# A change to a kernel

A Trainium2 kernel in Tile. Each change is traced through the code before it is run; then its result is given, and at the end why.

## The inputs

From the reference program:

~~~python
D_MODEL = 1024
BATCH = 1
SEQ = 512
DEPTH = 2
RW_HEADS = 8
RW_HEAD = 64
RW_DIM = RW_HEADS * RW_HEAD
RW_LORA_W = 64
RW_LORA_A = 64
RW_LORA_G = 128
RW_SPLITS = [RW_DIM, 2 * RW_DIM, 3 * RW_DIM, 3 * RW_DIM + RW_LORA_W,
             3 * RW_DIM + RW_LORA_W + RW_LORA_A]
SG_GROUPS = 4
SG_CHUNK = 128
SG_GROUP_DIM = 128
SG_DIM = SG_GROUPS * SG_GROUP_DIM
AB_SHIFT_DIM = 3 * RW_DIM + RW_LORA_W + RW_LORA_A + RW_LORA_G
AB_IN_DIM = AB_SHIFT_DIM + 2 * SG_DIM
AB_MIX_DIM = RW_DIM + SG_DIM
MLA_HEADS = 16
MLA_Q_RANK = 256
MLA_KV_RANK = 256
MLA_NOPE = 64
MLA_ROPE = 32
MLA_V = 64
MLA_QK = MLA_NOPE + MLA_ROPE
MLA_IN_DIM = MLA_Q_RANK + MLA_KV_RANK + MLA_ROPE
MLA_MIX_DIM = MLA_HEADS * MLA_V
ROPE_THETA = 10000.0
Q_BLOCK = 128
MEM_LEN = 256
XA_HEADS = 4
XA_HEAD = D_MODEL // XA_HEADS
MOE_GROUPS = 4
MOE_PER_GROUP = 8
MOE_EXPERTS = MOE_GROUPS * MOE_PER_GROUP
MOE_TOPK = 2
MOE_FF = 512
MOE_BLOCK = 128
DN_ALPHA = (2 * DEPTH) ** 0.25
LN_EPS = 1e-5
RMS_EPS = 1e-6
~~~

The reference program's inputs, by name, type and shape:

~~~text
x: float32 [1, 512, 1024]
mem: float32 [1, 256, 1024]
ab_w_in: float32 [1, 1024, 2816]
ab_mu: float32 [1, 1792]
rw_w0: float32 [1, 512]
rw_w2: float32 [1, 64, 512]
rw_a0: float32 [1, 512]
rw_a2: float32 [1, 64, 512]
rw_g2: float32 [1, 128, 512]
rw_k_k: float32 [1, 512]
rw_k_a: float32 [1, 512]
rw_r_k: float32 [1, 8, 64]
rw_gn_g: float32 [1, 512]
rw_gn_b: float32 [1, 512]
sg_ln_g: float32 [1, 4, 128]
sg_ln_b: float32 [1, 4, 128]
sg_ws: float32 [1, 4, 128, 128]
sg_b: float32 [1, 4, 128]
ab_w_out: float32 [1, 1024, 1024]
mla_w_in: float32 [1, 1024, 544]
mla_q_norm: float32 [1, 256]
mla_kv_norm: float32 [1, 256]
mla_wq_b: float32 [1, 256, 1536]
mla_wkv_b: float32 [1, 256, 2048]
mla_w_out: float32 [1, 1024, 1024]
ln1_g: float32 [2, 1024]
ln1_b: float32 [2, 1024]
xa_wq: float32 [2, 1024, 1024]
xa_wkv: float32 [2, 1024, 2048]
xa_wo: float32 [2, 1024, 1024]
ln2_g: float32 [2, 1024]
ln2_b: float32 [2, 1024]
moe_w_group: float32 [2, 1024, 4]
moe_b_group: float32 [2, 4]
moe_w_expert: float32 [2, 1024, 32]
moe_b_expert: float32 [2, 32]
moe_w_gate: float32 [2, 32, 1024, 512]
moe_w_up: float32 [2, 32, 1024, 512]
moe_w_down: float32 [2, 32, 512, 1024]
ln3_g: float32 [2, 1024]
ln3_b: float32 [2, 1024]
~~~

## The kernel

This version passes the check below. Parts that the changes do not touch are left out, as marked.

~~~python
import math
from contextlib import ExitStack, contextmanager
from itertools import islice
import numpy as np
import concourse.bass as bass
import concourse.tile as tile
from concourse import mybir
from concourse.bass import IndirectOffsetOnAxis
F32 = mybir.dt.float32
F32R = mybir.dt.float32r
BF16 = mybir.dt.bfloat16
I32 = mybir.dt.int32
# ... lines 13 to 18 left out
T = 512
NT = T // P
D = 1024
# ... lines 22 to 25 left out
SPAN = 1024
# ... lines 27 to 30 left out
class B:
    def __init__(self, nc, tc, A, out):
        self.nc, self.tc, self.A, self.out = nc, tc, A, out
        self.rings, self.nsplit = [], 4
# ... lines 35 to 50 left out
    def ring(self, st, name, n, at=0):
        p = self.pool(st, name, side="left")
        self.rings[at:at] = [(p, name, n)] * n
        st.callback(self.unring, name)
    def unring(self, name):
        self.rings = [r for r in self.rings if r[1] != name]
    def wtile(self, name="wc", dt=F32):
        p, tag, n = r = self.rings.pop(0)
        if n:
            self.rings.append(r)
        return p.tile([P, 2048], dt, name=name, tag=tag, bufs=n or 1)
    def same_tile(self, name):
        p, tag, n = self.rings[0]
        assert n == 1
        return p.tile([P, 2048], F32, name=name, tag=tag, bufs=1)
    def low(self):
        if isinstance(self.lo_eng, list):
            self.lo_eng.append(self.lo_eng.pop(0))
# ... lines 69 to 80 left out
    def gain(self, pool, n, l, tiles=(None, None)):
        return [self.bcast(pool, self.A[f"{n}_{x}"][l], D, f"ln{x}", t=t) for x, t in zip("gb", tiles)]
# ... lines 83 to 90 left out
    def rsqrt_steps(self, pool, v, n, eps, name, scale=1.0, op1=ALU.add):
# ... lines 92 to 104 left out
        for _ in range(3):
# ... lines 106 to 127 left out
    def layer_norm_steps(self, t, scale, g, b, share=256, src=None):
        V, S_, G_ = self.nc.vector, self.nc.scalar, self.nc.gpsimd
# ... lines 130 to 146 left out
def interleave(*gens):
    gens = [g if isinstance(g, tuple) else (g, 1) for g in gens]
    while gens:
        left = []
        for g, n in gens:
            try:
                for _ in range(n):
                    next(g)
                left.append((g, n))
            except StopIteration:
                pass
        gens = left
# ... lines 159 to 193 left out
def proj_cm(k, sp, w, c0, ncols, xh, xl, n, tag, consume, load=None):
    nc = k.nc
    cb = 0
    while cb * P < ncols:
# ... lines 198 to 212 left out
def proj_tm(k, sp, w, c0, xh, xl, ntok, tag, consume, by_token=False, order=(0, 1), fine=False):
    nc = k.nc
    pieces, ps = [], {}
    def mm(i, c, wh, wl):
        if i not in ps:
            ps[i] = k.psum(tag, name="ptm")
        for kk in range(2):
# ... lines 220 to 222 left out
            mm3(nc, ps[i], lh[:, j, s], ll[:, j, s], wh[:, kk, :], wl[:, kk, :], kc == order[0] * 4, kc == order[1] * 4 + 3)
    for half in order:
        raw = k.wchunk(w[half * 512:(half + 1) * 512, c0:c0 + 512].rearrange("(k p) n -> p k n", p=P),
                       (4, 512), name="wt")
        for q in range(2):
            wh, wl = wsplit(k, sp, raw[:, q * 2:q * 2 + 2, :], 2)
            if by_token:
                pieces.append((half * 2 + q, wh, wl))
# ... lines 231 to 242 left out
def run(gen):
    while True:
# ... lines 245 to 264 left out
def out_proj(k, pool, sp, w, yh, yl, gb, tags="ab", order=(0, 1), route=False, fine=False):
# ... lines 266 to 268 left out
    for half in range(2):
# ... lines 270 to 279 left out
        yield from proj_tm(k, sp, w, half * 512, yh, yl, NT, tags[half], consume, by_token=(half == 1), order=order, fine=fine)
def memory_keys(k, l, pool, place, mh, ml, tag):
# ... lines 282 to 284 left out
    def store(h):
        nc.scalar.dma_start(k.keys[l][:, h], t.pop(h).bitcast(F32))
# ... lines 287 to 297 left out
def memory_kv(k, l, place, sp, tag):
# ... lines 299 to 306 left out
    def store():
        while done:
            h, i, v = done.pop(0)
            for j in range(2):
                nc.sync.dma_start(k.vals[l][:, h:h + 2, j, i], v[j].bitcast(F32).rearrange("p (h d) -> p h d", h=2))
    for half in range(2):
        def consume(i, ps):
# ... lines 314 to 317 left out
            done.append((2 * half, i, v))
        yield from proj_tm(k, sp, A["xa_wkv"][l], D + half * 512, mh, ml, 2, tag, consume)
    store()
def early_keys(k, l, tag):
# ... lines 322 to 327 left out
    for b, _ in enumerate(memory_keys(k, l, None, lambda h: p.tile([P, D], F32R, name=f"kTe{h}", tag=f"last{h % 2}", bufs=1), mh, ml, tag)):
# ... lines 329 to 331 left out
def cross_attention(k, l, rs):
# ... lines 333 to 337 left out
    with ExitStack() as st:
# ... lines 339 to 354 left out
        with ExitStack() as s2:
# ... lines 356 to 371 left out
            def scores(h, i2):
# ... lines 373 to 379 left out
                V.tensor_reduce(mx, ps.rearrange("p (j m) -> p j m", j=2), axis=AX.X, op=ALU.min)
# ... lines 381 to 386 left out
            def values(h):
                pp = [k.psum("b", name=f"ppt{m}") for m in range(2)]
                for i2 in range(2):
                    e, sm = pe.pop((h, i2))
# ... lines 391 to 398 left out
                for m in range(2):
                    t = [pool.tile([P, T], F32R, name=f"pT{m}", tag=n, bufs=2) for n in ("ph", "pl")]
                    split(k, *t, pp[m], V)
                    pT.append(t)
# ... lines 403 to 433 left out
class Router:
    def __init__(self, k, rs, tmp, l, tag):
        self.k, self.tag, self.tmp = k, tag, tmp
        nc, A = k.nc, k.A
        self.p = p = k.pool(rs, f"hs{l}", side="left")
# ... lines 439 to 451 left out
        for n in range(EARLY):
            k.ring(rs, f"ring{l}{n}", 1, at=len(k.rings))
    def copy(self, i):
        return self.p.tile([P, KD, P], F32, name=f"hT{i}", tag=f"last{i % 2}", bufs=1)
# ... lines 456 to 485 left out
    def split(self, i):
        k = self.k
        if i == NT - 1:
            for j, t in enumerate((k.hhi, k.hlo)):
                t.append(self.p.tile([P, D], F32R, name=f"last{j}", tag=f"last{j}", bufs=1))
        k.nc.scalar.copy(k.hhi[i], k.h[:, i])
        k.nc.gpsimd.tensor_tensor(k.hlo[i], k.h[:, i], k.hhi[i].bitcast(F32), op=ALU.subtract)
    def logits(self, i):
        k, nc, V = self.k, self.k.nc, self.k.nc.vector
        pl = k.psum(self.tag, name="plog")
        hT = self.hT.pop(i)
# ... lines 497 to 521 left out
def cvec_layout(parts):
    cols, off = [], 0
    for name, v in parts:
# ... lines 525 to 527 left out
        cols.append(a)
# ... lines 529 to 532 left out
def mix_constants():
# ... lines 534 to 539 left out
    first = [np.tile((np.arange(T) % P != 0), (P, 1)), sel8.reshape(P, -1), p[:, None] <= p[None, :],
# ... lines 541 to 543 left out
    return [np.concatenate([np.asarray(a, np.float32) for a in x], 1) for x in (first, loop)]
MIXA, MIXB = mix_constants()
DECAY = math.exp(-0.5)
def mixer(k):
    nc, tc, A, c = k.nc, k.tc, k.A, k.cst
    V, S_, G_, E = nc.vector, nc.scalar, nc.gpsimd, nc.tensor
# ... lines 550 to 552 left out
    with ExitStack() as st:
# ... lines 554 to 556 left out
        KR = rw.tile([P, 4, 2, T], F32, name="KR")
# ... lines 558 to 568 left out
        with ExitStack() as s1:
# ... lines 570 to 588 left out
            def gates():
                for p in range(4):
                    for t, nm, r in ((vv[:, p], "w0", slice(0, 64)), (Bn[:, p], "a0", slice(64, 128))):
                        ps = k.psum("a", name="plora")
                        E.matmul(ps, wa2[r, p * P:(p + 1) * P], wa[r, :], start=True, stop=True)
                        last = S_.activation(t, ps, AF.Sigmoid, bias=col(nm, p))
                return last
# ... lines 596 to 630 left out
            last = gates()
# ... lines 632 to 634 left out
            for p in range(4):
                if p:
                    next(kgen)
                with tc.issue_after(last.ins):
# ... lines 639 to 641 left out
            def prep():
# ... lines 643 to 687 left out
                for i in range(1, 32):
                    V.tensor_tensor(prod[:, 0:i, 0:i], tr[:, 0:i, 0:i].rearrange("p j c -> p c j"),
                                    dd[:, None, 0:i, i].to_broadcast([P, i, i]), op=ALU.mult)
                    V.tensor_reduce(tr[:, i, 0:i], prod[:, 0:i, 0:i], axis=AX.X, op=ALU.add)
# ... lines 692 to 797 left out
            for n in (2, 2, 2, 2):
                next(fl)
                for _ in range(n):
                    next(pr)
            for _ in range(5):
                next(fl)
                for _ in range(4):
# ... lines 805 to 808 left out
        with ExitStack() as s2:
            k.keep_psums("mixl", a=4, b=4)
            k.ring(k.st, "ringB", 2)
            yp = k.pool(s2, "mxg", side="left")
# ... lines 813 to 823 left out
            def front(q):
                qs = chunk(q)
                F, VT = tl([8, 512], "F", 2), tl([512], "VT", 2)
                X0, X = tl([8, 128], "X0"), tl([8, 128], "X", 2)
                bv = tl([512], "bv", 2, tp)
                st_[q] = (F, VT, X, bv)
# ... lines 830 to 860 left out
                for n in range(2):
# ... lines 862 to 864 left out
                    (S_.copy, V.tensor_copy)[n](X[:, n * 4:n * 4 + 4], px.rearrange("p (u d) -> p u d", d=128))
                    yield
            def back(q):
                qs = chunk(q)
                F, VT, X, bv = st_[q]
                S0 = st_.get("S")
                Q, M = tl([4, 128], "Q", 2), tl([4, 64], "M", 2)
                for n in range(2):
                    pm = k.psum("b", name="pmq")
                    for w in range(2):
                        for j in range(2):
                            u = n * 4 + w * 2 + j
                            E.matmul(pm[64 * j:64 * j + 64, w * 192:w * 192 + 192], X[:, u, 64:128], F[:, u, 0:192], start=True, stop=True)
# ... lines 878 to 883 left out
                if q < NT - 1:
                    pn = k.psum("b", name="pn")
                    for p in range(4):
                        for j in range(2):
                            u, o = 2 * p + j, pn[64 * j:64 * j + 64, p * 64:p * 64 + 64]
                            E.matmul(o, F[:, u, 0:64], X[:, u, 0:64], start=(p == 0), stop=False, skip_group_check=True)
# ... lines 890 to 899 left out
                for p in range(4):
                    for j in range(2):
                        u, r = 2 * p + j, slice(64 * j, 64 * j + 64)
                        E.matmul(py[r, chunk(p)], X[:, u, 0:64], F[:, u, 64:192], start=(p == 0), stop=False, skip_group_check=True)
# ... lines 904 to 914 left out
            def tail(q):
                bv, yc = st_.pop(q)[3], st_.pop(("y", q))
# ... lines 917 to 945 left out
            op = out_proj(k, tp, sp, A["ab_w_out"], y, None, ln, tags="aa", order=(1, 0), fine=True)
            run(front(0))
            for q in range(NT - 1):
                gens = [back(q)]
                if q:
                    gens.append(tail(q - 1))
                gens.append((front(q + 1), 2))
# ... lines 953 to 959 left out
            def place(n, h=0):
                if n == "keys":
                    if not keys:
                        keys.append(rw.tile([P, 4096], F32R, name="mkeys", tag="KR", bufs=1))
# ... lines 964 to 988 left out
def mla(k):
# ... lines 990 to 992 left out
    with ExitStack() as st:
        k.keep_psums("mla", a=4, b=4)
        pool = k.pool(st, "mla")
        rt = pool.tile([P, ROPE.shape[1]], F32, name="rope")
        nc.gpsimd.dma_start(rt, A["rope"])
        qtab = [rt[:, 0:T], rt[:, T:2 * T]]
        cos = rt[:, 2 * T:2 * T + 128].rearrange("p (i c) -> p i c", i=NT)
        sin = rt[:, 2 * T + 128:2 * T + 256].rearrange("p (i c) -> p i c", i=NT)
        maskb = pool.tile([P, P], BF16, name="maskb")
        nc.gpsimd.tensor_copy(maskb, rt[:, 2 * T + 256:2 * T + 384])
# ... lines 1003 to 1011 left out
        def group_weights(hg):
# ... lines 1013 to 1015 left out
            for two, key in ((1, ("v", hg)), (0, hg)):
# ... lines 1017 to 1021 left out
                kvp[key] = hi, lo
        with ExitStack() as s1:
# ... lines 1024 to 1028 left out
            pp = [[k.psum("ab"[j], name="pin") for j in range(2)] for _ in range(NT)]
# ... lines 1030 to 1093 left out
        kE = [[None] * NB for _ in range(2)]
# ... lines 1095 to 1101 left out
        def group(hg):
            if ("v", hg) not in kvp:
                group_weights(hg)
            hi, lo = kvp.pop(("v", hg))
# ... lines 1106 to 1137 left out
        def scores(h, i):
# ... lines 1139 to 1144 left out
            V.tensor_reduce(mx, ps[:, :n], axis=AX.X, op=ALU.min)
# ... lines 1146 to 1154 left out
        def turn(h, i):
            n = (i + 1) * P
            pe, sm = pes.pop((h, i))
# ... lines 1158 to 1163 left out
        def values(h):
# ... lines 1165 to 1168 left out
            po, pT = pos[m], pTs.pop(h)
# ... lines 1170 to 1172 left out
            if j == 1:
                split(k, oh[:, m, :], ol[:, m, :], pos.pop(m))
        units = [(h, i) for h in range(NH) for i in range(NT)]
        prep(0)
        for n in range(len(units) + 5):
            if n < len(units):
                h, i = units[n]
                scores(h, i)
                if i == 1 and h + 1 < NH:
                    prep(h + 1)
            if 1 <= n < len(units) + 1:
                norm(*units[n - 1])
            if 3 <= n < len(units) + 3:
                turn(*units[n - 3])
            if 5 <= n and units[n - 5][1] == NT - 1:
                values(units[n - 5][0])
        s2.close()
        p3 = k.pool(st, "mla3")
        mm = pool.tile([P, 2, 2048], F32R, name="mm", tag="low")
        n = {"keys": 1024, "vh": 512, "vl": 512}
        mem = memory_kv(k, 1, lambda what, h=0: mm[:, int(what == "ml")] if what in ("mh", "ml")
                        else p3.tile([P, n[what]], F32R, name="m" + what, bufs=2), pool, "b")
        end_with(k, out_proj(k, pool, pool, A["mla_w_out"], oh, ol, k.gain(pool, "ln1", 1), tags="aa"), mem, 8, ExitStack())
def rope_tables():
    inv = (np.float32(10000.0) ** (-np.arange(16, dtype=np.float32) / np.float32(16))).astype(np.float32)
    ang = np.arange(T, dtype=np.float32)[:, None] * inv[None, :]
    cos, sin = np.cos(ang), np.sin(ang)
    c2 = np.concatenate([cos, cos], 1)
    s2 = np.concatenate([-sin, sin], 1)
    one = np.ones((T, 64), np.float32)
    even = np.concatenate([one, c2, s2], 1).T
    odd = np.concatenate([c2, s2, one], 1).T
    tm = [a.reshape(NT, P, 32).transpose(1, 0, 2).reshape(P, -1) for a in (c2, s2)]
    p = np.arange(P)
    mask = np.where(p[None, :] <= p[:, None], 0.0, BIG)
    scale = -(96 ** -0.5)
    return np.concatenate([even * scale, odd * scale] + tm + [mask], 1).astype(np.float32)
ROPE = rope_tables()
def mla_in_layout(w):
    return np.concatenate([w[:, :256], w[:, 512:528], w[:, 256:512], w[:, 528:]], -1)
def mla_wq_layout(w):
    w = w.reshape(256, 16, 96)
    nope, pe = w[:, :, :64], w[:, :, 64:]
    sw = np.concatenate([pe[:, :, 16:], pe[:, :, :16]], -1)
    out = np.empty((256, 16, 128), w.dtype)
    out[:, 0::2] = np.concatenate([nope, pe, sw], -1)[:, 0::2]
    out[:, 1::2] = np.concatenate([pe, sw, nope], -1)[:, 1::2]
    return out.reshape(256, 2048)
class WorkTiles:
    PLACES = {"wy": ("yh0", "yh1", "yl0", "yl1"), "wc": ("C",)}
    def __init__(self, k, pool):
        self.pool, self.views = pool, {}
        k.rings += [(pool, n, 0) for n in self.PLACES]
        self.early, self.late = self.scratch("xg", D), self.scratch("xT", D)
        self.get("G", F32R)
    def get(self, name, dt=F32, n=512):
        if name not in self.views:
            for place, names in self.PLACES.items():
                if name in names:
                    t = self.pool.tile([P, 2048], dt, name=place, tag=place, bufs=1)
                    self.views.update((x, t[:, j * 512:(j + 1) * 512]) for j, x in enumerate(names))
                    return self.views[name]
            self.views[name] = self.pool.tile([P, n], dt, name=name, tag=name, bufs=1)
        return self.views[name]
    def scratch(self, name, n):
        t, used = self.pool.tile([P, n], F32, name=name + "s", tag=name, bufs=1), [0]
        def make(shape, dt=F32):
            o, m = used[0], math.prod(shape)
            used[0] += m * mybir.dt.size(dt) // 4
            assert used[0] <= n
            v = t[:, o:used[0]]
            v = v if dt == F32 else v.bitcast(dt)
            if len(shape) == 1:
                return v
            d = "abc"[:len(shape)]
            return v.rearrange(f"p ({' '.join(d)}) -> p {' '.join(d)}", **dict(zip(d, shape)))
        return make
class ExpertWeights:
    def __init__(self, k, l):
        self.k, self.l = k, l
        todo = [(2 * pr + j, what, half) for pr in range(NE // 2) for what in "gud" for half in range(2) for j in range(2)]
        n = len(k.rings)
        self.todo = iter(todo[:7] + todo[8:10] + todo[12:n] + todo[7:8] + todo[10:12] + todo[n:])
        self.left = len(todo)
        self.ready, self.last = {}, []
        for _ in range(n):
            self.load()
    def load(self):
        k, A, l = self.k, self.k.A, self.l
        key = e, what, half = next(self.todo)
        self.left -= 1
        name = f"w{what}{l}_{e}_{half}"
        if what == "d":
            src = A["moe_w_down"][l, e, half * 256:(half + 1) * 256, :].rearrange("(k p) d -> p k d", p=P)
            if e < NE - 2 or half == 0:
                self.ready[key] = k.wchunk(src, (2, D), name=name)
                return
            self.ready[key] = k.wtile(name).rearrange("p (a b) -> p a b", a=2)
            self.last.append((self.ready[key], src))
            if len(self.last) == 2:
                for kk in range(2):
                    for t, x in self.last:
                        k.nc.sync.dma_start(t[:, kk], x[:, kk])
        else:
            w = A["moe_w_gate"] if what == "g" else A["moe_w_up"]
            src = w[l, e, half * 512:(half + 1) * 512, :].rearrange("(k p) f -> p k f", p=P)
            self.ready[key] = k.wchunk(src, (4, FF), name=name)
    def take(self, *key):
        if key not in self.ready:
            self.load()
        return self.ready.pop(key)
    def load_all(self):
        while self.left:
            self.load()
def routing(k, pool, keep, work, rt, l):
    nc, A, c = k.nc, k.A, k.cst
    h = k.h
    kept = ("tab", "key", "R", "o32", "val0", "val1")
    first = ("ge", "gr", "sel", "x0e", "x0r", "x1e", "x1r", "ohb", "tm")
    early, late, hot = work.early, work.late, work.scratch("hh", FF)
    def tl(shape, name, dt=F32):
        if name in kept or name in ("rhs0", "rhs1"):
            return (keep if name in kept else pool).tile([P] + list(shape), dt, name=name)
        return (early if name in first else late)(shape, dt)
    V = nc.vector
    L = k.router.L
    gl = L[:, :, 0:4]
    gm = tl([NT], "gm")
    V.tensor_reduce(gm, gl, axis=AX.X, op=ALU.max)
    gmb = gm[:, :, None].to_broadcast([P, NT, 4])
    def flat(t):
        return t.rearrange("p i n -> p (i n)")
    def firsts(x, mb, n, name):
        eq, run = tl([NT, n], name + "e"), tl([NT, n], name + "r")
        V.tensor_tensor(eq, x, mb, op=ALU.is_equal)
        V.tensor_tensor_scan(flat(run), c[f"two{n}"], flat(eq), 0.0, op0=ALU.mult, op1=ALU.add)
        return run
    lim = firsts(gl, gmb, 4, "g")
    V.tensor_scalar(lim, lim, 1.0, 2 * BIG, op0=ALU.is_equal, op1=ALU.mult)
    sel = tl([NT, 4, 8], "sel")
    V.scalar_tensor_tensor(sel, lim[:, :, :, None].to_broadcast([P, NT, 4, 8]), BIG,
                           L[:, :, 4:36].rearrange("p i (g e) -> p i g e", g=4), op0=ALU.subtract, op1=ALU.min)
    sel = sel.rearrange("p i g e -> p i (g e)")
    oo = tl([2, NT, NE], "o32")
    o32 = [oo[:, j] for j in range(2)]
    ohb = tl([NT, NE], "ohb", BF16)
    m = []
    for j in range(2):
        mj = tl([NT], f"m{j}")
        V.tensor_reduce(mj, sel, axis=AX.X, op=ALU.max)
        f = firsts(sel, mj[:, :, None].to_broadcast([P, NT, NE]), NE, f"x{j}")
        if j == 1:
            V.scalar_tensor_tensor(ohb, f, 1.0, o32[0], op0=ALU.is_equal, op1=ALU.add)
        V.tensor_scalar(o32[j], f, 1.0, None, op0=ALU.is_equal)
        if j == 0:
            V.scalar_tensor_tensor(sel, o32[0], -3 * BIG, sel, op0=ALU.mult, op1=ALU.add)
        m.append(mj)
    pr = k.psum("g", name="prank")
    nc.tensor.matmul(pr[:, :(NT + 1) * NE], c["oneb"], c["slotsb"], start=True, stop=False)
    nc.tensor.matmul(pr[:, :NT * NE], c["ltb"], flat(ohb), start=False, stop=False)
    for j in range(NT):
        nc.tensor.matmul(pr[:, (j + 1) * NE:(NT + 1) * NE], c["oneb"], ohb[:, j:j + 1].to_broadcast([P, NT - j, NE]),
                         start=False, stop=(j == NT - 1))
    p3 = pr[:, :(NT + 1) * NE].rearrange("p (i n) -> p i n", n=NE)
    key = tl([2, NT], "key")
    tm = tl([2, NT, NE], "tm")
    V.tensor_tensor(tm.rearrange("p j i n -> p j (i n)"), oo.rearrange("p j i n -> p j (i n)"),
                    pr[:, None, :NT * NE].to_broadcast([P, 2, NT * NE]), op=ALU.mult)
    V.tensor_reduce(key.rearrange("p j i -> p (j i)"), tm.rearrange("p j i n -> p (j i) n"), axis=AX.X, op=ALU.add)
    rt.update(key=key, o32=o32)
    yield
    R = tl([NT + 1, NE], "R")
    V.tensor_tensor(R[:, :NT], p3[:, :NT], c["slot"][:, None, :].to_broadcast([P, NT, NE]), op=ALU.subtract)
    V.tensor_copy(R[:, NT], p3[:, NT])
    rt.update(R=R)
    gs = tl([NT, 4], "gs")
    V.tensor_tensor(gs, gl, gmb, op=ALU.subtract)
    ge = tl([NT, 4], "gx")
    nc.scalar.activation(ge, gs, AF.Exp)
    pg = tl([NT], "pg")
    V.tensor_reduce(pg, ge, axis=AX.X, op=ALU.add)
    V.reciprocal(pg, pg)
    ex = tl([NT], "ex")
    V.tensor_tensor(ex, m[1], m[0], op=ALU.subtract)
    nc.scalar.activation(ex, ex, AF.Exp)
    vals = [tl([NT, 2], f"val{j}") for j in range(2)]
    for j in range(2):
        nc.scalar.copy(vals[j][:, :, 0], c["tokid"])
    gt = [v[:, :, 1] for v in vals]
    V.tensor_scalar(gt[0], ex, 1.0, None, op0=ALU.add)
    V.reciprocal(gt[0], gt[0])
    V.tensor_tensor(gt[0], gt[0], pg, op=ALU.mult)
    V.tensor_tensor(gt[1], gt[0], ex, op=ALU.mult)
    rowoh = hot([NT, P])
    ptb = k.psum("y", name="ptab")
    n = 0
    for j in range(2):
        poh = tl([NT, 16], f"poh{j}")
        V.tensor_reduce(poh, o32[j].rearrange("p i (a b) -> p i a b", b=2), axis=AX.X, op=ALU.add)
# ... lines 1372 to 1374 left out
        V.tensor_reduce(row, tp, axis=AX.X, op=ALU.add)
        V.scalar_tensor_tensor(row, row, -2.0 * SPAN, key[:, j], op0=ALU.mult, op1=ALU.add)
# ... lines 1377 to 1387 left out
    rt.update(tab=tab, vals=vals)
class ExpertRows:
    def __init__(self, k, pool, work, key, first, rows, tab, wts, col):
        self.k, self.pool, self.key, self.first_row, self.rows = k, pool, key, first, rows
        self.tab, self.wts, self.col = tab, wts, col
        self.work = work.get
        self.hidden = lambda: work.get("hh")
        self.ps = {}
    def select(self):
        k, pool, V = self.k, self.pool, self.k.nc.vector
        io, off = self.rows, self.key
        if self.first_row != 0.0:
            off = pool.tile([P, 2, NT], F32, name="koff", tag="koff", bufs=2)
            V.tensor_scalar(off, self.key, self.first_row, None, op0=ALU.subtract)
        self.G = G = self.work("G", F32R).rearrange("p (i n) -> p i n", n=P)
# ... lines 1403 to 1406 left out
    def scatter(self):
        k = self.k
        self.C = self.work("C", F32R)
# ... lines 1410 to 1412 left out
    def gather(self):
        k, nc = self.k, self.k.nc
        self.xg = self.pool.tile([P, D], F32, name="xg", tag="xg", bufs=1)
        for n in range(2):
            s = slice(n * 512, (n + 1) * 512)
            pg = k.psum("t", name="pg")
            for i in range(NT):
                for hv, last in ((k.hhi, False), (k.hlo, True)):
                    nc.tensor.matmul(pg, self.G[:, i, :], hv[i][:, s], start=(i == 0 and not last), stop=(i == NT - 1 and last))
            r = nc.scalar.copy(self.xg[:, s], pg)
        return r
    def turn(self):
        k, nc = self.k, self.k.nc
        self.xT = self.work("xT", n=D).rearrange("p (i n) -> p i n", n=P)
# ... lines 1427 to 1432 left out
    def first(self, what):
        k, nc, col = self.k, self.k.nc, self.col
        M = P // col
        self.ps[what] = ps = k.psum("g", name="p" + what)
        for half in range(2):
            w = [self.wts(j, what, half) for j in range(col)]
            for kk in range(4):
                for j in range(col):
                    nc.tensor.matmul(ps[j * M:(j + 1) * M, :], self.xT[:, half * 4 + kk, j * M:(j + 1) * M],
                                     w[j][:, kk, :], start=(half == 0 and kk == 0), stop=(half == 1 and kk == 3))
        if what == "g":
            self.hh = self.hidden()
            nc.scalar.activation(self.hh, ps, AF.Silu)
        else:
            nc.vector.tensor_mul(self.hh, self.hh, ps)
# ... lines 1448 to 1454 left out
    def second(self):
        k, nc, col = self.k, self.k.nc, self.col
        M = P // col
        py = [k.psum("y", name=f"py{n}") for n in range(2)]
# ... lines 1459 to 1467 left out
        for n in range(2):
            yh, yl = (self.work(f"{x}{n}", F32R) for x in ("yh", "yl"))
            nc.scalar.activation(yh, py[n], AF.Copy, scale=self.tab()[:, 1:2])
            nc.vector.scalar_tensor_tensor(yl, py[n], self.tab()[:, 1:2], yh.bitcast(F32), op0=ALU.mult, op1=ALU.subtract)
            self.y.append((yh, yl))
    def scattered(self, i, n, ps, start):
        yh, yl = self.y[n]
        for y, last in ((yh, False), (yl, True)):
            self.k.nc.tensor.matmul(ps, self.C[:, i * P:(i + 1) * P], y, start=start and not last, stop=last)
    def combine(self, first=0, tags="cccccccc"):
        k = self.k
        for m, tag in enumerate(tags):
            i, n = first + m // 2, m % 2
            s = slice(n * 512, (n + 1) * 512)
            pc = k.psum(tag, name="pc")
            self.scattered(i, n, pc, True)
            k.nc.vector.tensor_add(k.h[:, i, s], k.h[:, i, s], pc)
def overflow(k, pool, work, l, rt):
# ... lines 1486 to 1491 left out
    cnt = rt["R"][:, NT]
# ... lines 1493 to 1502 left out
    R = rt["R"][:, :NT]
# ... lines 1504 to 1507 left out
    V.tensor_scalar(b128, base, 128.0, None, op0=ALU.mult)
    V.tensor_tensor(t, t, b128[:, None, :].to_broadcast([P, NT, NE]), op=ALU.add)
    key = tl([2, NT], "key")
    tm = tl([NT, NE], "tm")
    for j in range(2):
        V.tensor_tensor(tm, rt["o32"][j], t, op=ALU.mult)
        V.tensor_reduce(key[:, j], tm, axis=AX.X, op=ALU.add)
    cur = tl([1], "cur")
    V.tensor_scalar(cur, base[:, 0:1], 0.0, None, op0=ALU.mult)
    n = nc.values_load(nt[0:1, 0:1], min_val=0, max_val=NB - 1)
    with tc.For_i(0, n, 1):
        c128 = tl([1], "c128")
        V.tensor_scalar(c128, cur, 128.0, None, op0=ALU.mult)
        koff = tl([2, NT], "koff")
        V.tensor_scalar(koff, key, c128, None, op0=ALU.subtract)
        le = tl([NE], "le")
        V.tensor_scalar(le, inc, cur, None, op0=ALU.is_le)
        ex = tl([1], "ex")
        V.tensor_reduce(ex, le, axis=AX.X, op=ALU.add)
        V.tensor_scalar(ex, ex, float(l * NE), None, op0=ALU.add)
        wi = tl([2, KD], "wi")
        V.scalar_tensor_tensor(wi[:, 0], ex.to_broadcast([P, KD]), float(D), c["krow"], op0=ALU.mult, op1=ALU.add)
        V.scalar_tensor_tensor(wi[:, 1], ex.to_broadcast([P, KD]), float(FF), c["krow"], op0=ALU.mult, op1=ALU.add)
        wx = tl([2, KD], "wx", I32)
        V.tensor_copy(wx, wi)
        po = k.psum("t", name="povt")
        m = 0
        for j in range(2):
            for i in range(NT):
                oh = pool.tile([P, P], F32, name="ooh", tag="ooh", bufs=2)
                V.tensor_scalar(oh, c["iota"], koff[:, j, i:i + 1], None, op0=ALU.is_equal)
                nc.tensor.matmul(po[:, :2], oh, rt["vals"][j][:, i, :], start=(m == 0), stop=(m == 7))
                m += 1
        tg = tl([2], "tg")
        V.tensor_copy(tg, po[:, :2])
        def wts(j, what, half):
            nk, nf = (2, D) if what == "d" else (4, FF)
            v = k.same_tile("wo").rearrange("p (a b) -> p a b", a=nk)
            src = A[{"g": "moe_w_gate", "u": "moe_w_up", "d": "moe_w_down"}[what]]
            for kk in range(nk):
                col = half * nk + kk
                nc.gpsimd.indirect_dma_start(
                    out=v[:, kk, :], out_offset=None, in_=src.rearrange("l e r f -> (l e r) f"),
                    in_offset=IndirectOffsetOnAxis(ap=wx[:, 1 if what == "d" else 0, col:col + 1], axis=0))
            return v
        x = ExpertRows(k, pool, work, key, c128, c["iota"], lambda: tg, wts, 1)
        x.hidden = lambda: x.xg[:, :FF]
        x.select(), x.scatter(), x.gather(), x.turn(), x.first("g"), x.first("u"), x.turn_hidden(), x.second(), x.combine()
        V.tensor_scalar(cur, cur, 1.0, None, op0=ALU.add)
def moe(k, rs, l, last, filler=None):
    nc, tc, A = k.nc, k.tc, k.A
    V = nc.vector
    h = k.h
    with ExitStack() as st:
        st.enter_context(k.psums(f"moe{l}", g=2, t=2, y=2, c=2))
        sp = st.enter_context(ExitStack())
        pool = k.pool(sp, f"moe{l}")
        rp = k.pool(sp, f"rt{l}")
        rt = {}
        n = len(k.rings)
        for j in range(EARLY, RD):
            k.ring(rs, f"ring{l}{j}", 1, at=n)
        work = WorkTiles(k, pool)
        st.enter_context(tc.manual_schedule(engines={mybir.EngineType.SP}))
        W = ExpertWeights(k, l)
        X = [ExpertRows(k, pool, work, None, 2.0 * SPAN * pr, k.cst["code"], lambda pr=pr: rt["tab"][:, pr],
                        lambda j, what, half, pr=pr: W.take(2 * pr + j, what, half), 2)
             for pr in range(NE // 2)]
        with ExitStack() as s1:
            route = routing(k, k.pool(s1, f"rtt{l}"), rp, work, rt, l)
            next(route)
            for x in X:
                x.key = rt["key"]
            with tc.issue_after(X[0].select().ins):
                gathered = X[0].gather()
                run(route)
            with tc.issue_after(gathered.ins):
                for i in range(NT):
                    k.router.accumulate(i)
            X[0].turn()
# ... lines 1588 to 1606 stand in the diff
                    x.second()
                    x.scatter()
        sums = {}
        def accumulator(i):
            sums[i] = [k.psum("cgty"[i], name=f"pacc{i}") for n in range(2)]
            for n in range(2):
                nc.tensor.matmul(sums[i][n], k.cst["ident"], h[:, i, n * 512:(n + 1) * 512], start=True, stop=False)
        accumulator(0)
        x.second()
        x.scatter()
        g = k.bcast(pool, A["ln3_g"][l], D, "g3", t=work.get("xT"))
        b = k.bcast(pool, A["ln3_b"][l], D, "b3", tag="xg")
        if filler:
            next(filler)
        for i in range(1, NT):
            accumulator(i)
        for i in range(NT):
            for n in range(2):
                x.scattered(i, n, sums[i][n], False)
        mv = [rp.tile([P, 2, 2], F32, name=f"mv3_{j}", tag=f"mv3_{j}") for j in range(2)]
        def stats(j):
            for i in range(2 * j, 2 * j + 2):
                st3 = k.ln_stats(rp, i)
                for n in range(2):
                    V.bn_stats(st3[:, n], sums[i][n])
                    yield
                V.bn_aggr(mv[j][:, i % 2], st3)
                yield
        def scales(j):
            r = yield from k.rsqrt_steps(rp, mv[j][:, :, 1], 2, 1e-5, f"ln3_{j}")
            nm = rp.tile([P, 2], F32, name=f"nm3_{j}", tag=f"nm3_{j}")
            V.scalar_tensor_tensor(nm, mv[j][:, :, 0], -1.0, r, op0=ALU.mult, op1=ALU.mult)
            yield
            scale[j] = [(mv[j][:, i, 0:1], r[:, i:i + 1], nm[:, i:i + 1]) for i in range(2)]
        def norms(j):
            for i in range(2 * j, 2 * j + 2):
                yield from k.layer_norm_steps(h[:, i, :], scale[j][i % 2], g, b, src=sums[i], share=448 if last else 256)
                if last:
                    nc.sync.dma_start(k.out[i * P:(i + 1) * P, :], h[:, i, :])
        scale = {}
        with tc.manual_schedule(engines={mybir.EngineType.SP, mybir.EngineType.DVE}) if last else ExitStack():
            run(stats(0))
            interleave((scales(0), 2), stats(1))
            interleave((scales(1), 2), norms(0))
            run(norms(1))
        if filler:
            run(filler)
CST = {}
def constants():
    parts = []
    off = 0
    def add(name, a):
        nonlocal off
        a = np.asarray(a, np.float32).reshape(P, -1)
        CST[name] = (off, a.shape[1])
        off += a.shape[1]
        parts.append(a)
    p = np.arange(P)
    add("ident", np.eye(P))
    add("lt", (p[:, None] < p[None, :]))
    add("one", np.ones((P, P)))
    add("iota", np.tile(p, (P, 1)))
    e = np.arange(NE)
    add("code", np.tile(p // CAP * SPAN + p % CAP, (P, 1)))
    add("slot", np.tile(e * SPAN, (P, 1)))
    add("slots", np.tile(np.concatenate([np.tile(e * SPAN / P, NT), 0 * e]), (P, 1)))
    add("two4", np.tile(2.0 * (np.arange(4) > 0), (P, NT)))
    add("two32", np.tile(2.0 * (e > 0), (P, NT)))
    add("tokid", p[:, None] + P * np.arange(NT)[None, :] + 1)
    add("krow", p[:, None] + P * np.arange(KD)[None, :])
    return np.concatenate(parts, 1)
CONST = constants()
def build(nc, tc, A, out, phases):
    k = B(nc, tc, A, out)
    with ExitStack() as st:
        k.dram = st.enter_context(tc.tile_pool(name="dram", bufs=1, space=DRAM))
        k.st = st
        k.const = k.pool(st, "const", side="left")
        ct = k.const.tile([P, CONST.shape[1]], F32, name="cst")
        k.cst = {n: ct[:, o:o + s] for n, (o, s) in CST.items()}
# ... lines 1687 to 1697 left out
        for ph in phases:
            if ph[0] != "mix" and len(k.rings) == 2:
# ... lines 1700 to 1702 left out
            elif ph[0] == "moe":
                with ExitStack() as rs:
                    k.ring(rs, "ringC", 4)
                    with k.psums("rt", a=4), ExitStack() as tmp:
# ... lines 1707 to 1764 left out
~~~

## The check

Each version is built for the chip and then run in the instruction-level simulator with its race detector on. The run must end, and the outputs must be finite and agree with the reference within bounds. A version can fail by a data race, a semaphore race, a deadlock, NaN or inf, wrong values, a read of memory that it has not written, or a refusal by the build. The simulator fills memory that was never written with NaN and refuses most reads of bytes that still belong to an earlier tile. Tile gives a tile its slot at its first write; tiles of one tag take their slots in the order in which the code first writes them, while other ready work may be reordered; a deadlock over slots is found when the kernel is built. The race detector takes semaphore waits and drains, with what follows from them, as order. Queue order serves between TensorE's matmuls and transposes, except in the row-tile case below; on another engine it does not order a compute instruction's write after an earlier compute instruction's read, whatever the distance. It also counts as data races, when nothing orders them, two engines on one PSUM bank and 32-partition quadrant, reads included; two matmuls from different row tiles of one tiling mode into one bank and quadrant; and two Pool instructions in which different Q7 cores both read or both write the same 16 partitions, the cores being counted from each operand's start partition. A wait on an engine's compute instruction covers its earlier compute instructions. Most reads of SBUF or PSUM bytes last written under another tensor's name are refused, padding included.

## Change 1, to the kernel above

~~~diff
--- before.py
+++ after.py
@@ -1588,19 +1588,20 @@
         with tc.manual_schedule(engines={mybir.EngineType.PE}):
             for n, x in enumerate(X):
                 more = n + 1 < len(X)
-                if not more:
+                x.first("g")
+                x.first("u")
+                if n:
+                    X[n - 1].combine(0, "ccyy")
+                if n == len(X) - 2:
+                    X[n - 1].combine(2, "cccc")
                     W.load_all()
                     while k.rings[0][2] != 1:
                         k.rings.append(k.rings.pop(0))
                     overflow(k, pool, work, l, rt)
-                x.first("g")
-                x.first("u")
-                if n:
-                    X[n - 1].combine(0, "ccyy")
                 if more:
                     X[n + 1].select(), X[n + 1].gather()
                 x.turn_hidden()
-                if n:
+                if n and n != len(X) - 2:
                     X[n - 1].combine(2, "cccc")
                 if more:
                     X[n + 1].turn()
~~~

### Trace

1. Diff, in order.
 - `x.first("g")` and `x.first("u")` now lead every trip. They touch `xT`, `hh`, PSUM tag `g` and the g/u weight slots.
 - `X[n - 1].combine(0, "ccyy")` stays behind them. It touches `C`, `yh*`, `yl*` and tags c and y.
 - At `n == len(X) - 2` come `combine(2, "cccc")`, `W.load_all()`, the ring rotation and `overflow(...)`, all formerly at the start of the last trip. They touch every ring slot and all the work tiles but `hh`.
 - The later `combine(2, ...)` is skipped on that trip.

2. Trips. `NE` is 32, so `len(X)` is 16.
 - n=0: g, u, select/gather of X[1], turn_hidden, no combine.
 - n=7: both halves of X[6].combine, in their old places.
 - n=14: g and u of X[14], X[13].combine(0), X[13].combine(2), load_all, overflow, then X[15].select and gather.
 - n=15: X[14].combine(0) and combine(2).
 Every block up to X[14] is still combined exactly once for token tiles 0-1 and once for 2-3.

3. Does overflow spoil live work tiles on trip 14? It rewrites `G`, `C`, `xT`, `yh*`, `yl*` and `xg`. X[14].gather has read G, both `first` calls have read xT, and X[13] has used C and y. X[14]'s `hh` is still live, but `x.hidden = lambda: x.xg[:, :FF]` keeps overflow off it. The body of turn_hidden is left out. As far as printed, the values are safe here, safer than on trip 15, where overflow came between X[15].turn and X[15].first.

4. PSUM. The added `combine(2, "cccc")` follows "ccyy" on tag c, which has 2 buffers. Each `pc` is closed by its add into `k.h` before its slot comes round again, and PE keeps its written order. No later PE instruction is needed to free one, so this closes.

5. How many weight tiles does load_all hold? `todo` has 16*2*3*2 = 192 entries, 12 per pair: four g, four u, four d. `take` calls `self.load()` only for a missing key, so once the first `len(k.rings)` tiles are used up, loads equal takes. After X[14]'s g and u the takes are 14*12 + 8 = 176. Left: 192 - 176 = 16, namely X[14]'s four d tiles and X[15]'s twelve. In the old place 15*12 = 180 were taken and 12 were left.

6. Who reads those 16? X[14]'s d tiles are read in `x.second()`, after overflow on the same trip. X[15]'s g and u tiles are read on trip 15, its d tiles in the `x.second()` behind the trips. None is released before `with tc.For_i(0, n, 1)` in overflow.

7. What does overflow need? `k.same_tile("wo")` takes `self.rings[0]` with `bufs=1`, so that slot's weight tile must already be released. At least 17 recurring slots are required: 16 held plus one free. The old place needed 13. The entries `wy` and `wc` have n=0, so `wtile` does not append them again and they do not count.

8. Can there be 17? `RD` and the base rings are left out, so a bound comes from space. A slot is [P, 2048] fp32 = 8192 bytes, and 17 are 139264. Also live in the loop:
 - h: 4*1024*4 = 16384.
 - `hhi` and `hlo`: 32768.
 - `wy` and `wc`: 16384.
 - xg and xT: 8192.
 - G and hh: 4096.
 - cst: 128*5 (ident, lt, one, iota, code) + 32 + 160 + 16 + 128 + 4 + 8 = 988 floats = 3952.
 Sum: 139264 + 81776 = 221040 bytes. The Trainium skill's SBUF page gives about 208 KiB usable, or 212992 bytes. Seventeen exceed it by 8048 before the routing tables are counted. So at most 16 slots exist.

9. Follow it. With 16 slots all are held, and whichever slot the rotation brings to `rings[0]`, its tile awaits a matmul placed after the loop. With 15 or fewer, the load that wraps round already wants the slot of X[14]'s first d tile while SP is in manual order before the loop.

10. Could PE run X[14].second early? The block is `manual_schedule(engines={mybir.EngineType.PE})`, so PE keeps its written order, and the `For_i` stands between as control flow with all-engine barriers. The loop's weight gather waits for a release by `x.second()`, and `x.second()` waits for the loop. A zero trip count does not help, because slots are assigned when the kernel is built.

11. Weighing. Value order, combine counts and PSUM close. The slot cycle holds on every schedule: 16 unread weight tiles plus one for `wo` against at most 16 slots. The forecast is a deadlock over ring slots, found by the build. The remaining doubt lies in the hidden ring declarations and placement.

Verdict before the run: it deadlocks (chance of passing: 7 in 100).

### Result

The version deadlocked.

~~~text
DeadlockException: Deadlock detected!
Tile wd0_31_1_6951 (needed by I-6953, InstDMACopy from kernel.py::1275) is waiting for a slot of tag 'ringC0' of pool 'ringC0' (bufs=4); all of that tag's slots are held by wd0_28_0_6922, wd0_30_1_6950, wd0_31_0_6948, wg0_30_1_6934.
If the tiles on a line above must be live at the same time, raise bufs= for their tag or give some of them another tag.
  line 1762, in kernel: with tile.TileContext(nc) as tc:
~~~

## Trying a fix

Step 9's case of 15 or fewer slots: `wd0_31_1`, the last of 16 loads, wants a `ringC0` slot; among its four holders is `wd0_28_0`, which X[14] reads only after the loop. `load_all` must follow X[14]'s takes, as it did on trip 15; `overflow` can stay.

~~~diff
--- before.py
+++ after.py
@@ -1589,4 +1589,6 @@
             for n, x in enumerate(X):
                 more = n + 1 < len(X)
+                if not more:
+                    W.load_all()
                 x.first("g")
                 x.first("u")
@@ -1595,5 +1597,4 @@
                 if n == len(X) - 2:
                     X[n - 1].combine(2, "cccc")
-                    W.load_all()
                     while k.rings[0][2] != 1:
                         k.rings.append(k.rings.pop(0))
~~~

At `overflow` all 176 loaded tiles have been taken and read, so no ring slot is held and `wo` finds one. X[14] then loads four d tiles on demand, and trip 15 loads twelve, as before the change, still ahead of the split last pair's use. New are weight loads after the loop, one reusing the slot of `wo`, and a rotated ring order. Neither closes a cycle; left-out lines of `overflow` remain the main doubt. Chance of passing: 82 in 100.

The patched version passed the check.

The run confirms that moving `load_all` behind the loop closes the deadlock; it was not run on a chip. "`load_all` must follow X[14]'s takes" is too strong: directly after `overflow`, before those takes, it would stand behind the loop as well, though that place was not run. The patch cures the fault for the check and keeps `overflow` on trip 14. Change 1 had placed the last 16 weight loads ahead of the loop; all 16 now follow it. The forecast's doubt rested on left-out lines.

## Why change 1 failed

A tile keeps its slot until its last use, read or write, is over, so a load ahead of the loop cannot take a slot whose reader stands behind it. The message names the waiting load and the four holders of its tag; that their readers stand behind the loop is read from the code. Before the change, `load_all` ran one trip later, when X[14]'s down tiles had been taken and their matmuls already stood ahead of the loop; the 12 tiles left fitted into the ring.

On a chip. The build stops while the instructions are being ordered, so no program exists and nothing reaches a chip.

The trace in hindsight. Steps 5 and 6 decided it, with the count of unread tiles before the loop, and step 9 names the branch that occurred, a wrapping load. One statement in step 1 is false: `combine(2, "cccc")` was not formerly at the start of the last trip. It stood after `x.turn_hidden()` on the same trip, as the diff shows; `W.load_all()`, the rotation and `overflow(...)` came from the last trip. The forecast does not depend on it. The sums in step 8 recount to 221040 bytes, 8048 over 212992, but that `hhi` and `hlo` take 32768 rests on left-out lines, as does the number of ring entries. The result settles that the stop is at the last weight load, so the tile `wo` of steps 7 and 10 was not the one reported.

To carry over. When a loop and the loads ahead of it move to before the readers of those loads, count the tiles still unread at the loop and compare them, tag by tag, with the slots, including one for the loop's own tile.
